# A change to a kernel

A Trainium2 kernel in raw Bass. Each change is traced through the code before it is run; then its result is given, and at the end why.

## The inputs

From the reference program:

~~~python
D_MODEL = 1024
BATCH = 1
SEQ = 128
DEPTH = 1
DEC_BATCH = 1
DEC_SEQ = 512
PAST_LEN = 128
GRID_W = 64
D_CONV = D_MODEL // 2
CONV_GROUPS = 8
CONV_WIDTH = 3
GLA_HEADS = 4
GLA_DV = (D_MODEL - D_CONV) // GLA_HEADS
GLA_DK = GLA_DV // 2
GLA_DK_TOT = GLA_HEADS * GLA_DK
GLA_DV_TOT = GLA_HEADS * GLA_DV
GLA_LOW_RANK = 16
GLA_TAU = 16.0
GLA_CHUNK = 64
N_EXPERTS = 16
EC_CAPACITY_FACTOR = 2
D_EXPERT = 1024
N_MOD = 6
EPS = 1e-6
SPLIT_SIZES = (D_CONV, D_CONV, D_CONV, GLA_DK_TOT, GLA_DK_TOT, GLA_DV_TOT, GLA_DV_TOT, 2 * GLA_LOW_RANK)
P_TOT = 3 * D_CONV + 2 * GLA_DK_TOT + 2 * GLA_DV_TOT + 2 * GLA_LOW_RANK
kernel_name = "hybrid_conv_gla_ec_moe_diffusion_step"
_drawn_inputs = setup_inputs
def setup_inputs(seed: int = 0) -> dict:
    key = jax.random.key(seed)
    ks = jax.random.split(key, 24)
    nrm = lambda k, shape, s: jax.random.normal(k, shape, jnp.float32) * s
    D = D_MODEL
    return {
        "x_prompt": nrm(ks[0], (BATCH, SEQ, D), 1.0),
        "x_sample": nrm(ks[1], (DEC_BATCH, DEC_SEQ, D), 1.0),
        "state_gla_fwd": nrm(ks[2], (DEC_BATCH, DEPTH, GLA_HEADS, GLA_DK, GLA_DV), 0.5),
        "state_gla_bwd": nrm(ks[3], (DEC_BATCH, DEPTH, GLA_HEADS, GLA_DK, GLA_DV), 0.5),
        "c": nrm(ks[4], (DEC_BATCH, D), 1.0),
        "c_ctx": nrm(ks[5], (D,), 1.0),
        "w_mod": nrm(ks[6], (DEPTH, D, N_MOD * D), 0.5 * D ** -0.5),
        "b_mod": nrm(ks[7], (DEPTH, N_MOD * D), 0.02),
        "g_norm1": 1.0 + nrm(ks[8], (DEPTH, D), 0.02),
        "g_norm2": 1.0 + nrm(ks[9], (DEPTH, D), 0.02),
        "w_in": nrm(ks[10], (DEPTH, D, P_TOT), D ** -0.5),
        "w_conv": nrm(ks[11], (DEPTH, CONV_WIDTH, D_CONV), CONV_WIDTH ** -0.5),
        "b_conv": nrm(ks[12], (DEPTH, D_CONV), 0.02),
        "w_a_up_f": nrm(ks[13], (DEPTH, GLA_LOW_RANK, GLA_DK_TOT), GLA_LOW_RANK ** -0.5),
        "b_a_f": 1.0 + nrm(ks[14], (DEPTH, GLA_DK_TOT), 0.5),
        "w_a_up_b": nrm(ks[15], (DEPTH, GLA_LOW_RANK, GLA_DK_TOT), GLA_LOW_RANK ** -0.5),
        "b_a_b": 1.0 + nrm(ks[16], (DEPTH, GLA_DK_TOT), 0.5),
        "g_gla_norm": 1.0 + nrm(ks[17], (DEPTH, GLA_HEADS, GLA_DV), 0.02),
        "w_out": nrm(ks[18], (DEPTH, D, D), D ** -0.5),
        "w_router": nrm(ks[19], (DEPTH, D, N_EXPERTS), D ** -0.5),
        "w_gate": nrm(ks[20], (DEPTH, N_EXPERTS, D, D_EXPERT), D ** -0.5),
        "w_up": nrm(ks[21], (DEPTH, N_EXPERTS, D, D_EXPERT), D ** -0.5),
        "w_down": nrm(ks[22], (DEPTH, N_EXPERTS, D_EXPERT, D), D_EXPERT ** -0.5),
        "g_final": 1.0 + nrm(ks[23], (D,), 0.02),
    }
def setup_inputs(seed=0):
    import zlib
    import numpy as np
    out = dict(_drawn_inputs(seed))
    spreads = {}
    factors = {'state_gla_fwd': 8.0,
     'state_gla_bwd': 8.0,
     'g_norm2': 7.779,
     'b_conv': 8.0,
     'g_gla_norm': 8.0,
     'g_final': 2.898}
    for name, (base, spread) in spreads.items():
        noise = np.random.default_rng([zlib.crc32(name.encode()), seed]).standard_normal(out[name].shape)
        drawn = base * np.exp(spread * noise) if base else spread * noise
        out[name] = __import__('jax').numpy.asarray(drawn.astype(out[name].dtype))
    for name, factor in factors.items():
        out[name] = (out[name] * factor).astype(out[name].dtype)
    return out
~~~

## The kernel

This version passes the check below. Parts that the changes do not touch are left out, as marked.

~~~python
from contextlib import ExitStack
import concourse.bass as bass
from concourse import mybir
F32 = mybir.dt.float32
F32R = mybir.dt.float32r
U32 = mybir.dt.uint32
I32 = mybir.dt.int32
ALU = mybir.AluOpType
ACT = mybir.ActivationFunctionType
AX = mybir.AxisListType
P = 128
D = 1024
KC = D // P
T_LAT, T_CTX = 512, 128
T = T_LAT + T_CTX
NT = T // P
HALF = T // 2
GRID_W = 64
CH = D // 2 // P
H, DK, DV = 4, 64, 128
# ... lines 21 to 24 left out
E = 16
CAP_L, CAP_C = 2 * T_LAT // E, 2 * T_CTX // E
SLOTS = CAP_L + CAP_C
NMOD = 6
# ... lines 29 to 36 left out
SLOT = 4 * D * 4
RING = 229368 // 32 * 32 - RING_SLOTS * SLOT
A_X = WORK
A_CONST = A_X + 20480
A_G2B = A_CONST + 3680
A_GFIN = A_G2B + 8192
# ... lines 43 to 47 left out
R_KD = R_QD + 10240
R_KST = R_KD + 10240
# ... lines 50 to 56 left out
W_XR = W_HI + 16384
# ... lines 58 to 74 left out
def first_phase_jobs():
    jobs = ["prm"] + [f"xT{t}" for t in range(NT)] + ["mod0", "mod2", "modT0", "modT2"]
    jobs += ["mod1", "mod3", "modT1", "modT3", "q0", "q1", "k0", "alow", "k1", "la0", "la1"]
    jobs += ["v0", "v1", "mod4", "v2", "mod9", "v3", "v4", "ks0", "ks1", "modT4", "modT9", "la2"]
    jobs += ["xc0", "mod5", "xc1", "mod10", "xc2", "modT5", "xc3", "modT10", "ks2"]
    jobs += ["xv0", "la3", "mod6", "xv1", "mod11", "xv2", "modT6", "xv3", "modT11", "ks3"]
# ... lines 81 to 92 stand in the diff
def claims_in_order():
    names = JOBS[:JOBS.index("mod1")] + OPENED
    names += [n for n in JOBS[JOBS.index("mod1"):JOBS.index("wo0")] if n not in OPENED and n not in LATE]
    return names + LATE + JOBS[JOBS.index("wo4") + 1:]
CLAIMS = claims_in_order()
def place_jobs():
    last = [None] * 4
    at = CLAIMS.index
# ... lines 101 to 103 left out
    for name in CLAIMS:
        free = [p for p in range(4) if ended(p)[0] < at(name)]
        pair = FORCED[name] if name in FORCED else min(free, key=ended)
        PAIR[name], BEFORE[name] = pair, last[pair]
# ... lines 108 to 125 left out
def job(name):
    return JOBS.index(name)
def build(nc, x_prompt, x_sample, s_fwd, s_bwd, c, c_ctx, w_mod, b_mod, g_norm1, g_norm2, w_in, w_conv, b_conv,
# ... lines 129 to 131 left out
    with ctx:
        def at(name, offset, shape, dt=F32):
            return nc.alloc_sbuf_tensor_at(name, shape, dt, offset=offset)
        def sem(name):
            return ctx.enter_context(nc.semaphore(name))
        const_next = [A_CONST]
        def small(name, shape, dt=F32):
            n = 4
            for s in shape[1:]:
                n *= s
            t = at(name, const_next[0], shape, dt)
            const_next[0] += (n + 31) // 32 * 32
            assert const_next[0] <= A_G2B
            return t
        x_sb = at("x_sb", A_X, [P, NT, D])
        ident = small("ident", [P, P])
        param = small("param", [P, R_ALL])
        mod = small("mod", [P, NMOD * KC, 2])
        scale1 = small("scale1", [P, KC, 2])
        scale2 = small("scale2", [P, KC, 2])
        eps_col = small("eps_col", [P, 1])
        one_col = small("one_col", [P, 1])
        eps2_col = small("eps2_col", [P, 1])
        rms = small("rms", [P, 6, NT])
        half_col = small("half_col", [P, 1])
        first_ctx = small("first_ctx", [CAP_C, 1], U32)
        hrms = small("hrms", [P, 6, H])
        dec = small("dec", [P, H, NCH])
        smax = small("smax", [P, 3, NT])
        gather_idx = small("gather_idx", [P, E], U32)
        row_l = small("row_l", [P, E], U32)
        row_c = small("row_c", [P, E], U32)
# ... lines 164 to 169 stand in the diff
        hT = at("hT", R_HLO, [P, KC, T])
        hT_lo = at("hT_lo", R_HLO, [P, KC, T], F32R)
        hT_hi = at("hT_hi", R_HT, [P, KC, T], F32R)
        states = at("states", A_X, [P, NCH, H, DV])
        u_sb = at("u_sb", R_U, [P, CH, T])
        og_sb = at("og_sb", R_U, [P, H, T])
        qd = at("qd", R_QD, [P, H, T])
        kd = at("kd", R_KD, [P, H, T])
        ksT = at("ksT", R_KST, [P, NT, H, P])
# ... lines 179 to 195 left out
        xr = at("xr", W_XR, [P, 2, D])
# ... lines 197 to 207 left out
        h2T = [at("h2T_0", A_GFIN, [P, KC, P]), at("h2T_1", RING + 4 * SLOT, [P, KC, P])]
# ... lines 209 to 228 left out
        probsT = at("probsT", RTK + 512, [E, T])
        probs_half = at("probs_half", RTK + 512, [48, 2 * P])
        merge = at("merge", RTK + 1536, [E, 4, CAP_L])
        topv_l = at("topv_l", RTK + 3072, [48, P])
        topv_c = at("topv_c", RTK + 3584, [E, P])
        topi_l = at("topi_l", RTK + 4096, [48, P], U32)
# ... lines 235 to 240 stand in the diff
        xs_square = at("xs_square", RING + 4 * SLOT, [P, 2, D])
        pairs = [ctx.enter_context(nc.psum_tensor(f"pair{i}", [P, 2 * 512], F32)) for i in range(4)]
        names = """job_done prm_in tail_in decay_in st_in const_ready mask_ready param_ready silu_ready o_root
            silu_zero decay_zero modrow_ready mod_sum mod_ready scale_ready ss_ready root_ready
# ... lines 245 to 251 stand in the diff
            left_in last_added last_ready last_sq last_sum last_root last_out tables_ready pad_ready
            fss_ready froot_ready gfin_in fin_ready fin_out fin_out_c finv_ready fin_scaled fin_pool""".split()
        (job_done, prm_in, tail_in, decay_in, st_in, const_ready, mask_ready, param_ready, silu_ready, o_root,
         silu_zero, decay_zero, modrow_ready, mod_sum, mod_ready, scale_ready, ss_ready, root_ready,
# ... lines 256 to 262 stand in the diff
         left_in, last_added, last_ready, last_sq, last_sum, last_root, last_out, tables_ready, pad_ready,
         fss_ready, froot_ready, gfin_in, fin_ready, fin_out, fin_out_c, finv_ready, fin_scaled, fin_pool) = [sem(n) for n in names]
        x_in = [sem(f"x_in{t}") for t in range(NT)]
        sums_back = [sem(f"sums_back{t}") for t in range(NT)]
        p1_full = [sem(f"p1_full{i}") for i in range(6)]
# ... lines 268 to 270 left out
        read_by = {"prm": [(param_ready, 1)], "alow": [(alow_ready, 1)], "pT": [(probsT_ready, 1)]}
        for i, u in enumerate(MOD_ORDER):
            read_by[f"mod{u}"] = [(modrow_ready, i + 1)]
            read_by[f"modT{u}"] = [(mod_sum, i + 1)]
        for t in range(NT):
            read_by[f"xT{t}"] = [(hT_low, t + 1), (hT_high, t + 1)]
            read_by[f"v{t}"] = [(v_sb_ready, t + 1)]
            read_by[f"att{t}"] = [(att_ready, 2 * (t + 1))]
            read_by[f"o{t}"] = [(o_sq, t + 1), (o_norm, t + 1)]
            read_by[f"oT{t}"] = [(yb_ready, t + 1)]
            read_by[f"wo{t}"] = [(wo_read, 2 * t + 2)]
# ... lines 282 to 287 stand in the diff
        read_by["pcT"] = [(idx_ready, 3)]
        for i, n in enumerate(("q0", "q1", "k0", "k1")):
            read_by[n] = [(qk_first, i + 1), (qk_second, i + 1)]
        for h in range(H):
            read_by[f"la{h}"] = [(abs_ready, h + 1), (min_ready, h + 1)]
            read_by[f"ks{h}"] = [(ksT_ready, h + 1)]
            read_by[f"og{h}"] = [(og_act, h + 1)]
        for j in range(CH):
            read_by[f"xc{j}"] = [(xc_ready, j + 1)]
            read_by[f"xv{j}"] = [(u_ready, j + 1)]
            read_by[f"xb{j}"] = [(ya_ready, j + 1)]
        for i in range(len(KV_PAIRS)):
            read_by[f"kv{i}"] = [(kv_ready, i + 1)]
        for v in range(2):
            read_by[f"g1_{v}"] = [(g1_ready, v + 1)]
            read_by[f"g2_{v}"] = [(g2_ready, v + 1)]
        def vec(t):
            return 0 if t < NT - 1 else 1
# ... lines 306 to 309 left out
        def claim(pe, name):
            if BEFORE[name]:
                for signal, value in read_by[BEFORE[name]]:
                    pe.wait_ge(signal, value)
            return pairs[PAIR[name]]
# ... lines 315 to 317 left out
        def result(eng, name):
            eng.wait_ge(job_done, job(name) + 1)
            return pairs[PAIR[name]]
# ... lines 321 to 333 left out
        def _(sp):
            def load_unit(n):
                name = UNITS[n]
                place, turns = unit_place(name)
                if turns:
                    last = max(i for i in range(n) if PLACES[i] == place)
                    sp.wait_ge(job_done, job(last_job(UNITS[last])) + 1)
# ... lines 341 to 352 left out
            for t in range(NT):
                src = x_sample[0, tile(t), :] if t < NT - 1 else x_prompt[0]
                sp.dma_start(x_sb[:, t, :], src).then_inc(x_in[t], 16)
# ... lines 356 to 360 left out
            for r in range(0, P, 2 * LR):
                sp.dma_start(w_decay[r:r + LR, :, 0:DK], w_a_up_f[0].rearrange("r (h d) -> r h d", d=DK)
                             ).then_inc(decay_in, 16)
                sp.dma_start(w_decay[r + LR:r + 2 * LR, :, DK:P], w_a_up_b[0].rearrange("r (h d) -> r h d", d=DK)
                             ).then_inc(decay_in, 16)
            sp.dma_start(w_router_sb[:, :, :], w_router[0].rearrange("(k p) n -> p k n", p=P)).then_inc(decay_in, 16)
# ... lines 367 to 377 left out
            sp.wait_ge(job_done, job("o4") + 1)
            for t in range(NT):
                src = x_sample[0, tile(t), :] if t < NT - 1 else x_prompt[0]
                sp.dma_start(x_sb[:, t, :], src).then_inc(x_in[t], 16)
            load_unit(UNITS.index("wo1"))
            def load_rows(n):
                e, u = divmod(n, 6)
                half = u // 2 if u < 4 else u - 4
                w = (w_gate, w_up)[u % 2] if u < 4 else w_down
                src = w[0, e, half * 512:(half + 1) * 512, :]
# ... lines 388 to 395 left out
            sp.wait_ge(yb_ready, NT)
            for n in range(3):
                load_rows(n)
            sp.wait_ge(wo_half, NT)
            load_rows(3)
            sp.wait_ge(job_done, job("wo4") + 1)
            load_rows(4)
            load_rows(5)
            sp.wait_ge(x2c_ready, 2)
            load_rows(6)
            sp.wait_ge(sums_in, 16 * (NT + 1))
            load_rows(7)
            sp.wait_ge(idx_ready, 3)
            load_rows(8)
            for n in range(TURNS, 6 * (E - 1)):
                load_later(n)
            sp.dma_start(gfin[:, :], g_final.partition_broadcast(P)).then_inc(gfin_in, 16)
            for n in range(6 * (E - 1), 6 * E):
                load_later(n)
            for t in range(NT):
# ... lines 416 to 420 left out
                sp.dma_start(x_sb[:, t, :], sum_l[tile(t), :] if t < NT - 1 else sum_c[0:P, :]).then_inc(sums_back[t], 16)
            for t in range(3):
                sp.wait_ge(fin_ready, t + 1)
                sp.dma_start(y_sample[0, tile(t), :], x_sb[:, t, :]).then_inc(fin_out, 16)
            sp.wait_ge(fin_pool, 1)
            sp.dma_start(y_sample[0, tile(3), :], x_sb[:, 3, :]).then_inc(fin_out, 16)
            sp.wait_ge(fin_pool, 2)
            sp.dma_start(y_prompt[0], x_sb[:, 4, :]).then_inc(fin_out_c, 16)
# ... lines 429 to 432 left out
        def _(pool):
# ... lines 434 to 462 left out
            pool.wait_ge(job_done, job("la3") + 1)
# ... lines 464 to 466 left out
            pool.wait_ge(job_done, job("o4") + 1)
# ... lines 468 to 470 left out
            pool.wait_ge(g1_ready, 2)
            for half in range(2):
                cols = slice(512 * half, 512 * half + 512)
                pool.wait_ge(wo4_read, half + 1)
                link(g.tensor_tensor(xr[:, 0, cols], xr[:, 0, cols], gate1b[:, 1, cols], ALU.mult))
                pool.wait_ge(x_in[NT - 1], 32)
                g.tensor_tensor(x_sb[:, NT - 1, cols], x_sb[:, NT - 1, cols], xr[:, 0, cols], ALU.add).then_inc(x2c_ready, 1)
# ... lines 478 to 484 left out
            g.tensor_tensor(rms[:, 5, c], rms[:, 3, c], rms[:, 4, c], ALU.mult).then_inc(rootc_ready, 1)
# ... lines 486 to 502 left out
            def add_rows(e):
# ... lines 504 to 506 left out
                g.indirect_dma_start(rows_l, bass.IndirectOffsetOnAxis(ap=row_l[:, e:e + 1], axis=0), y_l[:, e % 2, :], None,
                                     compute_op=ALU.add).then_inc(yl_added, 16)
# ... lines 509 to 511 left out
                g.indirect_dma_start(rows_c, bass.IndirectOffsetOnAxis(ap=row_c[:, e:e + 1], axis=0), y_c[:, e % 2, :], None,
                                     compute_op=ALU.add).then_inc(yc_added, 16)
# ... lines 514 to 528 left out
            for i, t in enumerate((3, 4)):
                pool.wait_ge(fin_scaled, i + 1)
                g.tensor_tensor(x_sb[:, t, :], x_sb[:, t, :], gfin[:, :], ALU.mult).then_inc(fin_pool, 1)
# ... lines 532 to 542 left out
        def _(act):
# ... lines 544 to 564 left out
            def mod_row(u):
                pp = result(act, f"mod{u}")
                i = MOD_ORDER.index(u)
                if i >= 2:
                    act.wait_ge(job_done, job(f"modT{MOD_ORDER[i - 2]}") + 1)
                a.activation(mod_rows[:, i % 2, :], pp[:, 0:512], ACT.Copy).then_inc(modrow_ready, 1)
# ... lines 571 to 573 left out
            for t in range(NT):
                act.wait_ge(x_in[t], 16)
# ... lines 576 to 579 left out
            a.activation(rms[:, 2, :], rms[:, 0, :], ACT.Sqrt, bias=eps_col[:, 0:1]).then_inc(root_ready, 1)
# ... lines 581 to 586 left out
            def split_hi(name, j):
                place, turns = unit_place(name)
                act.wait_ge(p1_full[place], 16 * (turns + 1))
                if name[:2] == "wo":
                    act.wait_ge(job_done, job(f"xb{j}" if name == "wo0" else "xb3") + 1)
                elif name == "qk":
                    act.wait_ge(job_done, job("mod2") + 1)
                else:
                    act.wait_ge(job_done, job(CHUNK_JOBS[CHUNK_UNITS[CHUNK_UNITS.index(name) - 1]][j]) + 1)
                a.activation(rounded(name)[:, :, tile(j)], p1w[place][:, :, tile(j)], ACT.Copy).then_inc(whi_ready, 1)
            def modulated(k):
                for v, cols in enumerate((slice(0, T_LAT), slice(T_LAT, T))):
                    ins = a.activation(hT[:, k, cols], hT[:, k, cols], ACT.Identity, bias=mod[:, k, v:v + 1],
                                       scale=scale1[:, k, v:v + 1])
                ins.then_inc(raw_odd, 1)
            def tokens_hi(k):
                act.wait_ge(raw_odd if k % 2 else raw_even, k // 2 + 1)
                a.activation(hT_hi[:, k, :], hT[:, k, :], ACT.Copy).then_inc(hT_hi_ready, 1)
            act.wait_ge(hT_low, NT)
            act.wait_ge(hT_high, NT)
            act.wait_ge(scale_ready, 1)
# ... lines 608 to 619 left out
            act.wait_ge(scale_ready, 2)
# ... lines 621 to 629 left out
            def decay(h):
# ... lines 631 to 637 left out
                a.activation(work_b[:, :], work_b[:, :], ACT.Ln, bias=one_col[:, 0:1]).then_inc(softplus_ready, 1)
                act.wait_ge(cum_ready, 2 * (h + 1))
                a.activation(work_a[:, :], work_b[:, :], ACT.Exp, scale=1.0 / TAU).then_inc(exp_b_ready, 1)
                a.activation(work_d[:, :], work_b[:, :], ACT.Exp, scale=-1.0 / TAU).then_inc(exp_mb_ready, 1)
                a.activation(dec[0:DK, h, :], work_b[0:DK, C - 1:T:C], ACT.Exp, scale=1.0 / TAU)
                a.activation(dec[DK:P, h, :], work_b[DK:P, 0:T:C], ACT.Exp, scale=1.0 / TAU).then_inc(dec_ready, 1)
                act.wait_ge(diff_ready, h + 1)
                a.activation(work_a[:, :], work_a[:, :], ACT.Exp, scale=1.0 / TAU).then_inc(exp_d_ready, 1)
# ... lines 646 to 649 left out
            def values(t):
                pp = result(act, f"v{t}")
                a.activation(v_sb[:, t, :], pp[:, 0:512], ACT.Copy).then_inc(v_sb_ready, 1)
            def conv_input(j):
                pp = result(act, f"xc{j}")
                a.activation(split(u_sb[:, j, :]), halves(pp), ACT.Copy).then_inc(xc_ready, 1)
# ... lines 656 to 685 left out
            def centre_tap(j):
                act.wait_ge(u_ready, j + 1)
                a.activation(yT[:, j, :], u_sb[:, j, :], ACT.Identity,
                             scale=param[:, R_CONV + CH + j:R_CONV + CH + j + 1],
                             bias=param[:, R_BCONV + j:R_BCONV + j + 1]).then_inc(conv_mid, 1)
# ... lines 691 to 706 left out
            def gate_row(name, v, dst, ready):
                pp = result(act, name)
                a.activation(dst[:, v, :], pp[:, :], ACT.Copy).then_inc(ready, 1)
# ... lines 710 to 735 left out
            def o_square(t):
                pp = result(act, f"o{t}")
                if t:
                    act.wait_ge(o_norm, t)
# ... lines 740 to 744 left out
                a.activation(hrms[:, 2, :], hrms[:, 0, :], ACT.Sqrt, bias=eps2_col[:, 0:1]).then_inc(o_root, 1)
            def mixed_hi(t):
                act.wait_ge(yb_ready, t + 1)
                act.wait_ge(ya_ready, CH)
                act.wait_ge(job_done, job("o4" if t < 2 else f"wo{t - 2}") + 1)
                a.activation(yT_hi[:, t % 2, :, :], yT[:, :, tile(t)], ACT.Copy).then_inc(yThi_ready, 1)
# ... lines 751 to 760 left out
            gate_row("g1_0", 0, gate1b, g1_ready)
            gate_row("g1_1", 1, gate1b, g1_ready)
            for j in range(4):
                split_hi("wo1", j)
            def second_norm(t):
                act.wait_ge(x2_ready, 2 * t + 2)
                square_sum(t)
                act.wait_ge(ss_ready, NT + t + 1)
                a.activation(rms[:, 2, t:t + 1], rms[:, 0, t:t + 1], ACT.Sqrt, bias=eps_col[:, 0:1]).then_inc(root_ready, 1)
            def store_rows(t):
                act.wait_ge(xr_ready, NT + t + 1)
                act.dma_start(hn[tile(t), :], xr[:, t % 2, :]).then_inc(hn_out[t % 2], 16)
                act.dma_start(sum_l[tile(t), :], x_sb[:, t, :]).then_inc(sums_in, 16)
            def h2_turn(t, half=0):
# ... lines 775 to 796 stand in the diff
                act.wait_ge(*((wo_half, NT) if half == 0 else (job_done, job("wo4") + 1)))
                a.activation(xr[:, 0, cols], pp[:, cols], ACT.Copy).then_inc(wo4_read, 1)
            act.wait_ge(smax_ready, 1)
            a.activation(probs[:, 0:NT - 1, :], probs[:, 0:NT - 1, :], ACT.Exp).then_inc(exp_ready, 1)
            act.wait_ge(hn_out[0], 32)
            act.wait_ge(job_done, job("x2T2") + 1)
            ctx_half(0)
            ctx_half(1)
            act.wait_ge(x2c_ready, 2)
            square_sum(NT - 1)
            act.wait_ge(rootc_ready, 1)
            a.activation(xr[:, 0, :], x_sb[:, NT - 1, :], ACT.Copy, scale=rms[:, 5, NT - 1:NT]).then_inc(xrc_ready, 1)
            h2_turn(NT - 1)
            h2_turn(NT - 1, 1)
            act.dma_start(hn[tile(NT - 1), :], xr[:, 0, :]).then_inc(hn_out[0], 16)
            act.dma_start(sum_c[0:P, :], x_sb[:, NT - 1, :]).then_inc(sums_in, 16)
            act.dma_start(sum_c[P:P + PAD, :], x_sb[0:PAD, NT - 1, :]).then_inc(sums_in, 16)
            act.wait_ge(smax_ready, 2)
            a.activation(probs[:, NT - 1, :], probs[:, NT - 1, :], ACT.Exp).then_inc(exp_ready, 1)
            def first_tokens():
                for kk in range(KC):
                    act.wait_ge(*((xTp_first, 1) if kk < KC // 2 else (xTp_done, 1)))
                    ins = a.activation(xT[:, 0, kk, 0:CAP_L], xT_ps(kk)[:, 0:CAP_L], ACT.Identity,
                                       bias=mod[:, 3 * KC + kk, 0:1], scale=scale2[:, kk, 0:1])
                    ins.then_inc(xT_first if kk < KC - 1 else xT_lat, 1)
            def tokens(e, k):
                act.wait_ge(xTp_done, e + 1)
                for kk in range(KC):
                    ins = a.activation(xT[:, k % 2, kk, 0:CAP_L], xT_ps(kk)[:, 0:CAP_L], ACT.Identity,
                                       bias=mod[:, 3 * KC + kk, 0:1], scale=scale2[:, kk, 0:1])
                ins.then_inc(xT_lat, 1)
            def final_squares(lo, hi):
                for t in range(lo, hi):
# ... lines 830 to 832 left out
                    a.activation(xs_square[:, t % 2, :], x_sb[:, t, :], ACT.Square, scale=D ** -0.5,
                                 accum_out=rms[:, 0, t:t + 1]).then_inc(fss_ready, 1)
            def expert(e, k):
# ... lines 836 to 843 left out
                else:
                    final_squares(3, NT)
                    act.wait_ge(fss_ready, NT)
                    a.activation(rms[:, 2, :], rms[:, 0, :], ACT.Sqrt, bias=eps_col[:, 0:1]).then_inc(froot_ready, 1)
                    act.wait_ge(finv_ready, 1)
                    for t in (3, 4):
                        a.activation(x_sb[:, t, :], x_sb[:, t, :], ACT.Copy, scale=rms[:, 5, t:t + 1]).then_inc(fin_scaled, 1)
# ... lines 851 to 863 left out
        def _(dve):
# ... lines 865 to 885 left out
            def mean_square(cols, ready):
                v.tensor_scalar(rms[:, 1, cols], rms[:, 0, cols], 1.0 / D, EPS, ALU.mult, ALU.add).then_inc(ready, 1)
# ... lines 888 to 904 left out
            def modulation(u):
# ... lines 906 to 908 left out
                v.tensor_reduce(mod[:, cols, :], src, AX.X, ALU.add).then_inc(mod_sum, 1)
                dve.wait_ge(mod_sum, MOD_ORDER.index(u) + 1)
                v.tensor_tensor(mod[:, cols, :], mod[:, cols, :],
                                param[:, R_BMOD + 4 * u:R_BMOD + 4 * u + 4].unsqueeze(2).to_broadcast([P, 4, 2]),
                                ALU.add).then_inc(mod_ready, 1)
            def scales(dst, chunk, g_row, u, lo, hi):
                dve.wait_ge(mod_ready, u)
                v.scalar_tensor_tensor(out=dst[:, lo:hi, :], in0=mod[:, chunk + lo:chunk + hi, :], scalar=1.0,
                                       in1=param[:, g_row + lo:g_row + hi].unsqueeze(2).to_broadcast([P, hi - lo, 2]),
                                       op0=ALU.add, op1=ALU.mult).then_inc(scale_ready, 1)
            dve.wait_ge(root_ready, 1)
            inverse_of(rms, slice(0, NT), EPS)
            for t in range(NT):
                v.tensor_scalar(xn[:, t, :], x_sb[:, t, :], rms[:, 5, t:t + 1], None, ALU.mult).then_inc(xr_ready, 1)
# ... lines 923 to 938 left out
            dve.wait_ge(scale_ready, 1)
# ... lines 940 to 963 left out
            dve.wait_ge(scale_ready, 2)
# ... lines 965 to 973 left out
            def decay(h):
                pp = result(dve, f"la{h}")
                dve.wait_ge(abs_ready, h + 1)
                v.tensor_scalar(split(work_a[:, :]), halves(pp), param[:, R_BA + h:R_BA + h + 1], 0.0,
                                ALU.add, ALU.min).then_inc(min_ready, 1)
# ... lines 979 to 981 left out
                v.tensor_tensor_scan(work_b[0:DK, :], scan_mask[0:DK, :], work_a[0:DK, :], 0.0,
                                     ALU.mult, ALU.add).then_inc(cum_ready, 1)
                v.tensor_tensor_scan(work_b[DK:P, ::-1], scan_mask[DK:P, ::-1], work_a[DK:P, ::-1], 0.0,
                                     ALU.mult, ALU.add).then_inc(cum_ready, 1)
# ... lines 986 to 997 left out
                if h >= 2:
                    dve.wait_ge(job_done, job(f"ks{h - 2}") + 1)
# ... lines 1000 to 1071 left out
            def state(n, d):
                rows = slice(0, DK) if d == 0 else slice(DK, P)
# ... lines 1074 to 1115 left out
            def att_mask(t):
                pp = result(dve, f"att{t}")
                if t >= 2:
                    dve.wait_ge(job_done, job(f"o{t - 2}") + 1)
# ... lines 1120 to 1125 left out
            def head_norm(t):
# ... lines 1127 to 1129 left out
                if t:
                    dve.wait_ge(job_done, job(f"oT{t - 1}") + 1)
                v.tensor_tensor(heads(norm_r[:, :]), heads(pp[:, 0:512]),
                                hrms[:, 5, :].unsqueeze(2).to_broadcast([P, H, DV]), ALU.mult).then_inc(o_norm, 1)
            def gated(t):
                pp = result(dve, f"oT{t}")
                dve.wait_ge(og_ready, H)
                v.tensor_tensor(yT[:, CH:KC, tile(t)], heads(pp[:, 0:512]), og_sb[:, :, tile(t)], ALU.mult
                                ).then_inc(yb_ready, 1)
# ... lines 1139 to 1162 left out
            split_lo("wo0", 2)
# ... lines 1164 to 1168 left out
            head_norm(4)
            gated_conv(3)
            split_lo("wo0", 3)
            mixed_lo(0)
            gated(4)
            mixed_lo(1)
# ... lines 1175 to 1199 stand in the diff
                    v.tensor_tensor(xr[:, t % 2, cols], pp[:, cols], gate1b[:, vec(t), cols], ALU.mult
# ... lines 1201 to 1217 stand in the diff
                dve.wait_ge(lg_ready, hi)
                link(v.tensor_reduce(smax[:, 0, tiles], logits[:, tiles, :], AX.X, ALU.max))
                v.tensor_tensor(probs[:, tiles, :], logits[:, tiles, :],
                                smax[:, 0, tiles].unsqueeze(2).to_broadcast([P, hi - lo, E]), ALU.subtract
                                ).then_inc(smax_ready, 1)
                dve.wait_ge(exp_ready, turn)
                link(v.tensor_reduce(smax[:, 1, tiles], probs[:, tiles, :], AX.X, ALU.add))
                link(v.reciprocal(smax[:, 2, tiles], smax[:, 1, tiles]))
                v.tensor_tensor(probs[:, tiles, :], probs[:, tiles, :],
                                smax[:, 2, tiles].unsqueeze(2).to_broadcast([P, hi - lo, E]), ALU.mult
                                ).then_inc(probs_ready, 1)
                pp = result(dve, ("pT", "pTc")[turn - 1])
# ... lines 1230 to 1243 left out
            def merge_halves():
# ... lines 1245 to 1251 left out
                v.tensor_tensor(selr[:, 4, 0:CAP_L], merge[:, 2, :], merge[:, 1, :], ALU.add).then_inc(selr_ready, 1)
# ... lines 1253 to 1259 left out
            dve.wait_ge(job_done, job("wo4") + 1)
            v.memset(xT[:, :, :, SLOTS:96], 0.0).then_inc(xT_zero, 1)
            pp = result(dve, "ixT")
            v.tensor_copy(gather_idx[0:CAP_L, :], pp[0:CAP_L, 0:E]).then_inc(idx_ready, 1)
            dve.wait_ge(selr_ready, 1)
            for b in range(2):
                v.tensor_scalar(selr[:, 0, b * CAP_L:(b + 1) * CAP_L], selr[:, 4, 0:CAP_L], 2.0, float(b), ALU.mult, ALU.add)
# ... lines 1267 to 1272 stand in the diff
            dve.wait_ge(selr_ready, 1)
            dve.wait_ge(job_done, job("ixT") + 1)
            v.tensor_scalar(selr[:, 4, CAP_L:SLOTS], topi_c[:, 0:CAP_C], float(T_LAT), None, ALU.add
                            ).then_inc(selr_ready, 1)
            for b in range(4):
                v.tensor_scalar(selr[:, 2, 32 * b:32 * b + CAP_C], topi_c[:, 0:CAP_C], 4.0, float(b), ALU.mult, ALU.add)
            v.tensor_copy(four(selr[:, 3, :])[:, :, 0:CAP_C],
                          topv_c[:, 0:CAP_C].unsqueeze(1).to_broadcast([E, 4, CAP_C])).then_inc(selr_ready, 1)
            pp = result(dve, "ixTc")
            v.tensor_copy(first_ctx[:, :], pp[0:CAP_C, E:E + 1])
            v.tensor_copy(gather_idx[CAP_L:SLOTS, :], pp[CAP_L:SLOTS, 0:E]).then_inc(idx_ready, 1)
            pp = result(dve, "pcT")
# ... lines 1285 to 1288 left out
            def tokens(e, k):
# ... lines 1290 to 1296 left out
                v.tensor_tensor(dst, src, by(scale2[:, :, 1:2]), ALU.mult).then_inc(xT_ctx, 1)
                dve.wait_ge(xT_ctx, 2 * e + 1)
                v.tensor_tensor(dst, dst, by(mod[:, 3 * KC:4 * KC, 1:2]), ALU.add).then_inc(xT_ctx, 1)
# ... lines 1300 to 1332 left out
            def last_sums(kind):
# ... lines 1334 to 1336 left out
                v.tensor_tensor(y[:, (E - 1) % 2, :], y[:, (E - 1) % 2, :], left[:, :], ALU.add).then_inc(last_added, 1)
# ... lines 1338 to 1367 left out
            dve.wait_ge(g2_ready, 2)
# ... lines 1369 to 1377 left out
        def _(pe):
            mm, turn = nc.tensor.matmul, nc.tensor.transpose
# ... lines 1380 to 1384 left out
            def end(ins, name):
                assert JOBS[done[0]] == name, (JOBS[done[0]], name)
                done[0] += 1
                ins.then_inc(job_done, 1)
            def turn_params():
                pe.wait_ge(prm_in, 160)
                pe.wait_ge(const_ready, 1)
                pp = claim(pe, "prm")
                end(turn(pp[:, 0:R_ALL], param_rows[:, :], ident[0:R_ALL, 0:R_ALL]), "prm")
            def mod_products(u):
                w = unit_wait(f"mod{u}")
                pe.wait_ge(silu_ready, 1)
                pp = claim(pe, f"mod{u}")
                for k in range(KC):
                    g = 32 * (k % 4)
                    ins = mm(pp[g:g + 32, 0:512], silu_c[:, k, :], w[:, k, :], start=k < 4, stop=k >= 4)
                end(ins, f"mod{u}")
            def mod_turn(u):
                i = MOD_ORDER.index(u)
                pe.wait_ge(modrow_ready, i + 1)
                pp = claim(pe, f"modT{u}")
# ... lines 1406 to 1411 stand in the diff
                for k in range(KC):
                    ins = turn(pp[:, tile(k)], rows[:, tile(k)], ident[:, :])
                end(ins, name)
            def passes(w_hi_part, w_lo_part, tokens_hi_part, tokens_lo_part):
                return ((w_hi_part, tokens_hi_part), (w_hi_part, tokens_lo_part), (w_lo_part, tokens_hi_part))
            def project(name, unit, j):
                pe.wait_ge(wlo_ready, SPLITS.index((unit, j)) + 1)
                pp = claim(pe, name)
                end(project_rows(pp, unit, j, range(KC)), name)
            def project_rows(pp, unit, j, rows):
                lo = w_lo[unit_place(unit)[0]]
                for k in rows:
                    for i, (w, h) in enumerate(passes(w_hi[:, k, tile(j)], lo[:, k, tile(j)], hT_hi[:, k, :],
                                                      hT_lo[:, k, :])):
                        for s in range(2):
                            ins = mm(pp[:, s * 512:s * 512 + HALF], w, h[:, s * HALF:(s + 1) * HALF],
# ... lines 1428 to 1440 left out
            def log_decay(h):
                pe.wait_ge(alow_ready, 1)
                pe.wait_ge(decay_in, 144)
# ... lines 1444 to 1562 left out
            def turn_heads(t):
                pe.wait_ge(o_norm, t + 1)
# ... lines 1565 to 1609 left out
            pe.wait_ge(mod_ready, 7)
            gate_rows(1, 2 * KC, 0)
            gate_rows(1, 2 * KC, 1)
            def output_projection(t, half, rows=range(KC)):
                pe.wait_ge(yTlo_ready, t + 1)
                pe.wait_ge(wlo_ready, SPLITS.index((f"wo{half}", 3)) + 1)
                pp = claim(pe, f"wo{t}") if half == 0 and rows[0] == 0 else pairs[PAIR[f"wo{t}"]]
                for k in rows:
                    for i, (w, y) in enumerate(passes(wo_hi[half][:, k, :], w_lo[half][:, k, :],
                                                      yT_hi[:, t % 2, k, :], yT_lo[:, k, tile(t)])):
                        ins = mm(pp[:, half * 512:(half + 1) * 512], y, w, start=k == 0 and i == 0,
                                 stop=k == KC - 1 and i == 2)
                if rows[-1] == KC - 1:
                    if half == 1:
                        end(ins, f"wo{t}")
                    else:
                        ins.then_inc(wo_half, 1)
            def router(t):
                pe.wait_ge(h2_low, t + 1)
# ... lines 1629 to 1654 stand in the diff
                for i, t in enumerate(tiles):
                    if i < 2:
                        ins = turn(pp[0:E, tile(i)], probs[:, t, :], ident[:, :])
                    else:
                        ins = mm(pp[32:32 + E, tile(i - 2)], probs[:, t, :], ident[:, :], start=True, stop=True)
                end(ins, name)
            def turn_indices(name, turns):
                pe.wait_ge(selr_ready, turns)
                pp = claim(pe, name)
                ins = turn(pp[:, 0:E], selr[:, 4, :], ident[0:E, 0:E])
                if turns == 2:
                    ins = turn(pp[0:CAP_C, E:2 * E], selr[:, 4, CAP_L:SLOTS], ident[0:E, 0:E])
                end(ins, name)
            def turn_choice():
                pe.wait_ge(selr_ready, 3)
                pp = claim(pe, "pcT")
                for q in range(4):
                    ins = turn(pp[:, q * E:(q + 1) * E], selr[:, q, :], ident[0:E, 0:E])
                end(ins, "pcT")
            turn_probs("pT", 1, range(NT - 1))
            def keep_warm(name, count):
                pp = claim(pe, name)
                for _ in range(count):
# ... lines 1678 to 1685 stand in the diff
            pe.wait_ge(mod_ready, 12)
            keep_warm("pTc", 8)
            turn_probs("pTc", 2, (NT - 1,))
            keep_warm("ixTc", 8)
            def turn_tokens(e, k):
                pe.wait_ge(xs_full[k % 2], 16 * (e // 2 + 1))
# ... lines 1692 to 1694 left out
                for kk in range(KC):
                    ins = turn(xT_ps(kk), xs[:, k % 2, tile(kk)], ident[0:SLOTS, 0:SLOTS])
                ins.then_inc(xTp_done, 1)
            def turn_first_rows(kk, rows):
                return turn(xT_ps(kk)[:, rows], xs[rows, 0, tile(kk)], ident[rows, rows])
# ... lines 1700 to 1814 left out
~~~

## The check

Each version is built for the chip and then run in the instruction-level simulator with its race detector on. The run must end, and the outputs must be finite and agree with the reference within bounds. A version can fail by a data race, a semaphore race, a deadlock, NaN or inf, wrong values, a read of memory that it has not written, or a refusal by the build. The simulator fills memory that was never written with NaN and refuses most reads of bytes that still belong to an earlier tile.

## Change 1, to the kernel above

~~~diff
--- before.py
+++ after.py
@@ -81,12 +81,12 @@
     jobs += ["og0", "mod7", "kv0", "kv1", "og1", "kv2", "kv3", "og2", "modT7", "kv4", "og3"]
     jobs += ["xb0", "mod8", "att0", "att1", "xb1", "modT8", "o0", "att2", "o1", "oT0", "att3", "xb2"]
     jobs += ["oT1", "o2", "att4", "o3", "oT2", "o4", "oT3", "xb3", "oT4", "g1_0", "g1_1"]
-    jobs += ["wo0", "wo1", "x2T0", "wo2", "lg0", "x2T1", "lg1", "wo3", "x2T2", "x2T3", "lg2", "lg3", "pT", "wo4", "x2T4", "ixT", "lg4", "pTc", "ixTc", "pcT", "g2_0", "g2_1"]
+    jobs += ["rb", "rbT", "wo0", "wo1", "x2T0", "x2T1", "lg0", "wo2", "lg1", "x2T2", "wo3", "lg2", "x2T3", "lg3", "pT", "wo4", "x2T4", "ixT", "lg4", "pTc", "ixTc", "pcT", "g2_0", "g2_1"]
     return jobs
 KV_PAIRS = [(0, 7), (1, 6), (2, 5), (3, 4), (8, 9)]
 JOBS = first_phase_jobs()
 OPENED = ["q0", "q1", "k0"]
-LATE = ["wo0", "wo1", "wo2", "x2T0", "lg0", "x2T1", "wo3", "lg1", "x2T2", "wo4", "x2T3", "lg2", "lg3", "pT"]
+LATE = ["wo0", "rbT", "wo1", "x2T0", "wo2", "x2T1", "lg0", "lg1", "wo3", "x2T2", "lg2", "wo4", "x2T3", "lg3", "pT"]
 HELD = {"q0": "modT3", "q1": "modT3", "k0": "modT3", "wo4": "pT"}
 FORCED = {"x2T4": 1, "ixT": 0, "lg4": 3, "pTc": 1, "ixTc": 3, "pcT": 1, "g2_0": 3, "g2_1": 1}
 PAIR, BEFORE = {}, {}
@@ -164,6 +164,8 @@
         gain = small("gain", [P, 2, E])
         last = small("last", [P, 6, 2])
         logits = small("logits", [P, NT, E])
+        shifted = small("shifted", [2, E])
+        shift_rows = small("shift_rows", [P, 2, E])
         w_router_sb = small("w_router_sb", [P, KC, E])
         gate2b = at("gate2b", A_G2B, [P, 2, D])
         gfin = at("gfin", A_GFIN, [P, D])
@@ -235,6 +237,7 @@
         topi_c = at("topi_c", RTK + 4608, [E, P], U32)
         selr = at("selr", RTK + 5120, [E, 5, P])
         pad_rows = at("pad_rows", RTK + 7680, [E, P])
+        w_scaled = at("w_scaled", R_KST + 8192, [P, KC, 2, E])
         hn = nc.dram_tensor("hn", [T, D], F32, kind="Internal").ap()
         sum_l = nc.dram_tensor("sum_l", [T_LAT, D], F32, kind="Internal").ap()
         sum_c = nc.dram_tensor("sum_c", [T_CTX + PAD, D], F32, kind="Internal").ap()
@@ -245,7 +248,7 @@
             xr_ready hT_low hT_high raw_even raw_odd hT_hi_ready hT_ready whi_ready wlo_ready yThi_ready yTlo_ready alow_ready qk_first qk_second abs_ready min_ready softplus_ready cum_ready
             exp_b_ready exp_mb_ready dec_ready diff_ready exp_d_ready ks_ready ksT_ready v_sb_ready xc_ready
             u_ready conv_mid conv_ready ya_ready og_act og_ready kv_ready state_step att_ready o_sq o_norm
-            yb_ready g1_ready g2_ready wo_half wo_read x2_ready h2_low h2_high lg_ready exp_ready
+            yb_ready g1_ready g2_ready wscaled_ready rb_ready rbT_ready wo_half wo_read x2_ready h2_low h2_high lg_ready exp_ready
             smax_ready probs_ready probsT_ready selr_ready idx_ready wo4_read x2c_ready rootc_ready xrc_ready xs_ctx xTc_done xTp_first xT_first state_out fin_state dve_chain act_chain
             pool_chain gu_used dl_done d_used xTp_done xT_lat xT_ctx xT_zero gul_done silu_lat silu_ctx act_l_ready
             act_c_ready aTp_l aTp_c aT_ready aTc_ready yl_ready yc_ready yl_added yc_added sums_in
@@ -256,7 +259,7 @@
          xr_ready, hT_low, hT_high, raw_even, raw_odd, hT_hi_ready, hT_ready, whi_ready, wlo_ready, yThi_ready, yTlo_ready, alow_ready, qk_first, qk_second, abs_ready, min_ready, softplus_ready, cum_ready,
          exp_b_ready, exp_mb_ready, dec_ready, diff_ready, exp_d_ready, ks_ready, ksT_ready, v_sb_ready, xc_ready,
          u_ready, conv_mid, conv_ready, ya_ready, og_act, og_ready, kv_ready, state_step, att_ready, o_sq,
-         o_norm, yb_ready, g1_ready, g2_ready, wo_half, wo_read, x2_ready, h2_low, h2_high, lg_ready,
+         o_norm, yb_ready, g1_ready, g2_ready, wscaled_ready, rb_ready, rbT_ready, wo_half, wo_read, x2_ready, h2_low, h2_high, lg_ready,
          exp_ready, smax_ready, probs_ready, probsT_ready, selr_ready, idx_ready, wo4_read, x2c_ready, rootc_ready, xrc_ready, xs_ctx, xTc_done, xTp_first, xT_first, state_out, fin_state, dve_chain,
          act_chain, pool_chain, gu_used, dl_done, d_used, xTp_done, xT_lat, xT_ctx, xT_zero, gul_done, silu_lat, silu_ctx,
          act_l_ready, act_c_ready, aTp_l, aTp_c, aT_ready, aTc_ready, yl_ready, yc_ready, yl_added, yc_added, sums_in,
@@ -282,6 +285,8 @@
             read_by[f"x2T{t}"] = [(h2_low, t + 1), (h2_high, t + 1)]
             read_by[f"lg{t}"] = [(lg_ready, t + 1)]
         read_by["wo4"] = [(wo4_read, 2)]
+        read_by["rb"] = [(rb_ready, 1)]
+        read_by["rbT"] = [(rbT_ready, 1)]
         read_by["pTc"] = [(probsT_ready, 2)]
         read_by["ixT"] = [(idx_ready, 1)]
         read_by["ixTc"] = [(idx_ready, 2)]
@@ -775,22 +780,15 @@
                 pp = result(act, f"x2T{t}")
                 if t >= 2:
                     act.wait_ge(job_done, job(f"lg{t - 2}") + 1)
-                for k in range(KC // 2 * half, KC // 2 * half + KC // 2):
-                    ins = a.activation(h2T[t % 2][:, k, :], pp[:, k * P:(k + 1) * P], ACT.Identity,
-                                       bias=mod[:, 3 * KC + k, vec(t):vec(t) + 1],
-                                       scale=scale2[:, k, vec(t):vec(t) + 1])
-                ins.then_inc((h2_low, h2_high)[half], 1)
-            act.wait_ge(scale_ready, 3)
+                rows = slice(KC // 2 * half, KC // 2 * half + KC // 2)
+                a.activation(h2T[t % 2][:, rows, :], pp[:, 512 * half:512 * half + 512].rearrange("p (k n) -> p k n", n=P),
+                             ACT.Copy).then_inc((h2_low, h2_high)[half], 1)
             for t in range(NT - 1):
-                if 1 <= t < NT - 2:
-                    h2_turn(t - 1)
+                second_norm(t)
                 if t + 2 < NT:
                     mixed_hi(t + 2)
-                second_norm(t)
-                if t == NT - 2:
-                    h2_turn(t - 1)
                 store_rows(t)
-            h2_turn(NT - 2)
+                h2_turn(t)
             def ctx_half(half):
                 pp = pairs[PAIR["wo4"]]
                 cols = slice(512 * half, 512 * half + 512)
@@ -1175,25 +1173,30 @@
             for j in range(4):
                 split_lo("wo1", j)
             dve.wait_ge(g1_ready, 2)
+            dve.wait_ge(job_done, job("oT4") + 1)
+            dve.wait_ge(scale_ready, 3)
+            dve.wait_ge(decay_in, 144)
+            for i in range(2):
+                ins = v.tensor_tensor(w_scaled[:, :, i, :], w_router_sb[:, :, :],
+                                      scale2[:, :, i:i + 1].to_broadcast([P, KC, E]), ALU.mult)
+            ins.then_inc(wscaled_ready, 1)
+            pp = result(dve, "rb")
+            v.tensor_copy(shifted[:, :], pp[0:2, 0:E]).then_inc(rb_ready, 1)
             def high_chunks(t):
                 pp = result(dve, f"x2T{t}")
                 if t >= 2:
                     dve.wait_ge(job_done, job(f"lg{t - 2}") + 1)
-                for k in range(KC // 2, KC):
-                    ins = v.tensor_scalar(h2T[t % 2][:, k, :], pp[:, k * P:(k + 1) * P],
-                                          scale2[:, k, vec(t):vec(t) + 1], mod[:, 3 * KC + k, vec(t):vec(t) + 1],
-                                          ALU.mult, ALU.add)
-                ins.then_inc(h2_high, 1)
+                v.tensor_copy(h2T[t % 2][:, KC // 2:, :], pp[:, 512:1024].rearrange("p (k n) -> p k n", n=P)
+                              ).then_inc(h2_high, 1)
             def router_row(t):
                 pp = result(dve, f"lg{t}")
-                v.tensor_copy(logits[:, t, :], pp[:, 0:E]).then_inc(lg_ready, 1)
-            dve.wait_ge(scale_ready, 3)
+                v.scalar_tensor_tensor(out=logits[:, t, :], in0=pp[:, 0:E], scalar=rms[:, 5, t:t + 1],
+                                       in1=shift_rows[:, vec(t), :], op0=ALU.mult, op1=ALU.add).then_inc(lg_ready, 1)
             for t in range(NT - 1):
+                pp = pairs[PAIR[f"wo{t}"]]
+                dve.wait_ge(x_in[t], 32)
                 if t >= 2:
                     dve.wait_ge(hn_out[t % 2], 16 * (t // 2))
-                    dve.wait_ge(job_done, job(f"x2T{t - 2}") + 1)
-                pp = pairs[PAIR[f"wo{t}"]]
-                dve.wait_ge(x_in[t], 32)
                 for half in range(2):
                     cols = slice(512 * half, 512 * half + 512)
                     dve.wait_ge(*((wo_half, t + 1) if half == 0 else (job_done, job(f"wo{t}") + 1)))
@@ -1201,17 +1204,21 @@
                                     ).then_inc(wo_read, 1)
                     dve.wait_ge(wo_read, 2 * t + half + 1)
                     v.tensor_tensor(x_sb[:, t, cols], x_sb[:, t, cols], xr[:, t % 2, cols], ALU.add).then_inc(x2_ready, 1)
-                if 1 <= t < NT - 1:
-                    high_chunks(t - 1)
+                if t == 0:
+                    pp = result(dve, "rbT")
+                    v.tensor_copy(shift_rows[:, :, :], pp[:, 0:2 * E].rearrange("p (v e) -> p v e", v=2)
+                                  ).then_inc(rbT_ready, 1)
                 if t + 2 < NT:
                     mixed_lo(t + 2)
+                if t == NT - 2:
+                    high_chunks(t)
                 dve.wait_ge(root_ready, t + 2)
                 inverse_of(rms, slice(t, t + 1), EPS)
                 normalise(t)
-                if t >= 2:
-                    router_row(t - 2)
-            high_chunks(NT - 2)
-            router_row(NT - 3)
+                if t < NT - 2:
+                    high_chunks(t)
+                if t:
+                    router_row(t - 1)
             router_row(NT - 2)
             def softmax(lo, hi, turn):
                 tiles = slice(lo, hi)
@@ -1267,6 +1274,7 @@
                 v.tensor_tensor(selr[:, 1, b * CAP_L:(b + 1) * CAP_L], topv_l[0:E, 0:CAP_L], merge[:, 0, :], ALU.max)
             dve.wait_ge(pad_ready, 1)
             v.tensor_copy(selr[:, 2, :], pad_rows[:, :])
+            dve.wait_ge(rootc_ready, 1)
             router_row(NT - 1)
             softmax(NT - 1, NT, 2)
             largest(probsT[:, T_LAT:T], CAP_C, topv_c, topi_c)
@@ -1406,6 +1414,23 @@
                 for j in range(4):
                     ins = turn(pp[:, tile(j)], mod_rows[:, i % 2, tile(j)], ident[:, :])
                 end(ins, f"modT{u}")
+            def turn_tile(t):
+                pe.wait_ge(*((x2_ready, 2 * t + 2) if t < NT - 1 else (x2c_ready, 2)))
+                turn_rows(f"x2T{t}", NT, x_sb[:, t])
+            def shift_products():
+                pe.wait_ge(mod_ready, 10)
+                pe.wait_ge(decay_in, 144)
+                pp = claim(pe, "rb")
+                for k in range(KC):
+                    ins = mm(pp[0:2, 0:E], mod[:, 3 * KC + k, :], w_router_sb[:, k, :], start=k == 0, stop=k == KC - 1)
+                end(ins, "rb")
+            def shift_spread():
+                pe.wait_ge(rb_ready, 1)
+                pp = claim(pe, "rbT")
+                for i in range(2):
+                    ins = mm(pp[:, i * E:(i + 1) * E], ident[0:2, i:i + 1].to_broadcast([2, P]), shifted[:, :],
+                             start=True, stop=True)
+                end(ins, "rbT")
             def turn_rows(name, ready, rows):
                 pe.wait_ge(xr_ready, ready)
                 pp = claim(pe, name)
@@ -1629,26 +1654,30 @@
                 pe.wait_ge(h2_high, t + 1)
                 pp = claim(pe, f"lg{t}")
                 for k in range(KC):
-                    ins = mm(pp[:, 0:E], h2T[t % 2][:, k, :], w_router_sb[:, k, :], start=k == 0, stop=k == KC - 1)
+                    ins = mm(pp[:, 0:E], h2T[t % 2][:, k, :], w_scaled[:, k, vec(t), :], start=k == 0, stop=k == KC - 1)
                 end(ins, f"lg{t}")
+            shift_products()
             output_projection(0, 0)
+            shift_spread()
             output_projection(1, 0)
             output_projection(0, 1)
             output_projection(1, 1)
+            turn_tile(0)
             output_projection(2, 0)
-            turn_rows("x2T0", NT + 1, xr[:, 0])
+            turn_tile(1)
+            pe.wait_ge(wscaled_ready, 1)
+            router(0)
             output_projection(2, 1)
-            router(0)
-            turn_rows("x2T1", NT + 2, xr[:, 1])
+            router(1)
             output_projection(3, 0)
-            router(1)
+            turn_tile(2)
             output_projection(3, 1)
-            turn_rows("x2T2", NT + 3, xr[:, 0])
-            output_projection(4, 0, range(5))
-            turn_rows("x2T3", NT + 4, xr[:, 1])
             router(2)
+            output_projection(4, 0, range(1))
+            turn_tile(3)
+            output_projection(4, 0, range(1, 2))
             router(3)
-            output_projection(4, 0, range(5, KC))
+            output_projection(4, 0, range(2, KC))
             def turn_probs(name, turns, tiles):
                 pe.wait_ge(probs_ready, turns)
                 pp = claim(pe, name)
@@ -1678,8 +1707,7 @@
                     mm(pp[:, 0:P], ident[:, :], ident[:, :], start=True, stop=True)
             output_projection(4, 1)
             keep_warm("x2T4", 6)
-            pe.wait_ge(xrc_ready, 1)
-            turn_rows("x2T4", NT + 4, xr[:, 0])
+            turn_tile(4)
             keep_warm("ixT", 8)
             turn_indices("ixT", 1)
             router(4)
~~~

### Trace

1. Hunks, in order.
 - Job lists: `rb` and `rbT` added; `x2T*`, `lg*`, `wo*` reordered in `JOBS` and `LATE`.
 - Constants: `shifted` and `shift_rows` added.
 - `w_scaled` at `R_KST + 8192`, 8·2·16·4 = 1024 bytes.
 - Semaphores `wscaled_ready`, `rb_ready`, `rbT_ready`, and `read_by` entries for `rb` and `rbT`.
 - ScalarE: `h2_turn` becomes a plain copy of a PSUM half; the `scale_ready` 3 wait goes; the loop is reordered.
 - VectorE: builds `w_scaled`, copies `shifted` and `shift_rows`; `high_chunks` becomes a copy; `router_row` applies `rms[:, 5]` and the shift; the `x2T{t-2}` wait goes.
 - VectorE context tile: new wait `rootc_ready`.
 - TensorE: `turn_tile`, `shift_products`, `shift_spread`; router uses `w_scaled`; the order of products changes; `pe.wait_ge(xrc_ready, 1)` goes.

2. Job order. TensorE ends `rb`, `rbT`, `wo0`, `wo1`, `x2T0`, `x2T1`, `lg0`, `wo2`, `lg1`, `x2T2`, `wo3`, `lg2`, `x2T3`, `lg3`, `pT`, `wo4`. The list in `JOBS` is the same, so the assertion in `end` holds. Claims run `wo0`, `rbT`, `wo1`, `x2T0`, `wo2`, `x2T1`, `lg0`, `lg1`, `wo3`, `x2T2`, `lg2`, `wo4`, `x2T3`, `lg3`, `pT`, matching `LATE`. The body of `ended` is left out, so exact pairs are not derived.

3. Constant space in bytes: ident 512, mod 384, scales 128, three columns 96, rms 128, half 32, first_ctx 32, hrms 96, dec 160 (10 chunks), smax 64, three index tables 192, gain 128, last 64, logits 320, shifted 64, shift_rows 128, router 512. That is 3040. `param` is the turn of `R_ALL` rows, at most 128, so at most 512. The sum is at most 3552, under 3680.

4. `w_scaled` storage. It covers `ksT` tile 4, heads 0 and 1 (8192 to 9216 of 10240). VectorE waits `job("oT4") + 1`, later than every `ks` and `kv` job. Other buffers near there are defined in lines left out; the printed lines show no conflict.

5. Does `pe.wait_ge(mod_ready, 10)` cover the shift chunk? `mod[:, 24:32]` is units 6 and 7. Job order gives 0, 2, 1, 3, 4, 9, 5, 10, 6, 11, 7, 8, so unit 7 is eleventh and 10 falls short by itself. However, the third `scales` call needs unit 8, the twelfth. Lines 1170 to 1174 plus the diff show no such call after `head_norm(4)`, so VectorE passes its `dve.wait_ge(mod_ready, u)` before that. `head_norm(4)` raises `o_norm` to 5, which `turn_heads(4)` waits for before `rb`. The low count is therefore covered by this chain, given that the unseen call waits for 12.

6. Shift operands. `rb`: [128,2] stationary, [128,16] moving, out `pp[0:2, 0:E]`. `rbT`: `ident[0:2, i:i+1]` broadcast to [2,128] against `shifted` [2,16] yields row i on every partition. The second start clears written-bits only, and nothing accumulates afterwards, so the first 16 columns keep their data. `decay_in` 144 is nine loads: eight of `w_decay` and the router.

7. Values. (x·scale2)·W·rms + shift·W equals the old normalised and modulated product. `router_row` has one PSUM tensor input, with an SBUF scalar and SBUF `in1`, which is legal for VectorE. `shift_rows` is written at t = 0 and first read in `router_row(0)` at t = 1, after several waited VectorE and TensorE steps.

8. Deadlock? t = 0: `rb` ends, VectorE copies `shifted`, TensorE does `wo0` half 0, `rbT`, both second halves; VectorE adds, raising `x2_ready` to 2; ScalarE norms, then `mixed_hi(2)`; `x2T0` needs only `x2_ready` 2. t = 1: `x2_ready` 4 allows `x2T1`, then `lg0` on `h2_low`/`h2_high` 1, before VectorE reads `lg0`. t = 3: VectorE `mixed_lo` is past its range, `high_chunks(3)` needs `x2T3`, which needs `x2_ready` 8, already raised. No cycle appears.

9. PSUM banks in `h2_turn`/`high_chunks`: ScalarE takes columns 0 to 511, VectorE 512 to 1023, separate banks. For t = 4 ScalarE takes both halves.

10. Removed wait on `x2T{t-2}`: it kept `xr[:, t % 2]` until TensorE had read it. TensorE now reads `x_sb`, and `hn_out[t % 2]` still protects the store's read. At t = 2 that is 16, at t = 3 also 16. This removal is covered.

11. Removed wait on `xrc_ready`: what else did it order? ScalarE issues `a.activation(xr[:, 0, :], x_sb[:, NT - 1, :], ...).then_inc(xrc_ready, 1)`, then `h2_turn(NT - 1)` and its second half, then `act.dma_start(hn[tile(NT - 1), :], xr[:, 0, :])`. Formerly TensorE waited `xrc_ready` before `x2T4`, and `h2_turn` waits for job `x2T4`. That gave the store a completed write through TensorE.

12. Now `turn_tile(4)` waits `(x2c_ready, 2)` and `xr_ready` NT, both possible before the activation starts. `h2_turn(4)` waits job `x2T4` and `lg2`; neither follows the activation. The printed ScalarE stream has no wait on `xrc_ready`, nor on `h2_low` or `h2_high`, before the store.

13. Could ScalarE's own order close it? The Trainium skill's PSUM page says the sequencer waits for earlier instructions to be dispatched, not completed. Its DMA page puts any needed wait on the issuing sequencer, while the data is moved by separate DMA engines. The contrasting `store_rows` has an explicit `xr_ready` wait. FIFO issue of the activations therefore does not order the DMA read of `xr[:, 0, :]` after the write. The other two stores there read `x_sb`, completed under `x2c_ready` 2.

14. `router_row(4)` reads `rms[:, 5, 4]` from Pool; the added `rootc_ready` wait orders it. ScalarE's dropped `scale_ready` 3 is replaced through `wscaled_ready` on TensorE and the later token jobs.

15. Weighing: shapes, job order, space and values hold up. The certain loss is the link from the write of the context row in `xr` to its store into `hn`. The forecast is that the race detector reports that SBUF write against the DMA read, whatever the actual timing delivers.

Verdict before the run: it fails with a data race (chance of passing: 9 in 100).

### Result

The version failed with a data race.

~~~text
RaceCondition: Single-core race (core 0)
READ(xr_108) without proper synchronization with prior op WRITE(xr_108) which is Activation instruction #214, but this READ is only synchronized with Activation instructions through #213. The current op is SDMA packets on HWDGE queue of Activation (qActDynamicHW) engines 0,1,2,3,4,5,6,7,8,9,10,11,12,13,14,15 (#13 on engine 0).
Prior Instruction I-1199 : ACT Activation wait:S[rootc_ready]>=1 out=[dt.float32@xr_108_set:[[2048, 128], [1, 1024]]] in=[dt.float32@x_sb_49_set+4096:[[5120, 128], [1, 1024]], 0, dt.float32@rms_58_set+29:[[30, 128], [1, 1]], 0] func=ActivationFunctionType.Copy  update:S[xrc_ready]++1
Current Instruction I-1206 : ACT DMACopy out=[dt.float32@hn_set+524288:[[1024, 128], [1, 1024]]] in=[dt.float32@xr_108_set:[[2048, 128], [1, 1024]]] queue=qActDynamicHW mode=Copy oob_is_err=True cce_op=AluOpType.bypass single_packet=False ant_dge_precooked=True  update:S[hn_out0]+=16
~~~

## Trying a fix

Step 12 found this fault. I-1199 is the Copy into `xr[:, 0, :]` that raises `xrc_ready`; I-1206 is the `hn` store, synchronized through Activation #213 while the write is #214. ScalarE must wait for `xrc_ready` 1 directly before the store; TensorE no longer reads `xr`.

~~~diff
--- before.py
+++ after.py
@@ -807,4 +807,5 @@
             h2_turn(NT - 1)
             h2_turn(NT - 1, 1)
+            act.wait_ge(xrc_ready, 1)
             act.dma_start(hn[tile(NT - 1), :], xr[:, 0, :]).then_inc(hn_out[0], 16)
             act.dma_start(sum_c[0:P, :], x_sb[:, NT - 1, :]).then_inc(sums_in, 16)
~~~

The new wait makes ScalarE see the completed Copy before it issues the store. Its only printed increment comes from an earlier instruction in the same stream, so count 1 is reachable and no cycle arises. The remaining risk is a second fault hidden behind this one: the lifetime of `w_scaled`, which `lg4` reads late, rests on left-out buffer definitions, as do the later uses of the ring. The single missing link weighs more. Chance of passing: 85 in 100.

The patched version failed with a data race.

~~~text
RaceCondition: Single-core race (core 0)
READ(w_scaled_157) without proper synchronization with prior op WRITE(ring6_128) that updates w_full6 to 16, but this READ only waited on w_full6 >= 0. The prior op is SDMA packets on HWDGE queue of SP (qSPDynamicHW) engines 0,1,2,3,4,5,6,7,8,9,10,11,12,13,14,15 (#55 on engine 0).
Prior Instruction I-241 :  SP DMACopy wait:S[x2c_ready]>=2 out=[dt.float32@ring6_128_set:[[4096, 128], [1024, 4], [1, 1024]]] in=[dt.float32@in_w_gate_set+1048576:[[1024, 128], [131072, 4], [1, 1024]]] queue=qSPDynamicHW mode=Copy oob_is_err=True cce_op=AluOpType.bypass single_packet=False ant_dge_precooked=True  update:S[w_full6]+=16
[cut]
~~~

### A second try, on top of the first

The first fault is gone; another that it hid now shows. Instruction I-241, on the SP queue, waits `x2c_ready` 2 and writes `ring6_128`, raising `w_full6`; a read of `w_scaled_157` waited on `w_full6` only to 0. The message is cut before the current instruction. The two buffers share bytes, which step 4 could not see. `router(0)` to `router(3)` end before `wo4`, and Pool raises `x2c_ready` only after `wo4`, so the reader is `router(4)`. `turn_tile(4)` waits for that same count, so `load_rows(6)` may land before `lg4` reads its weights. The new `w_scaled[:, k, vec(t), :]` operand set it off. The load must wait for `lg4`; moving the buffer instead would need space among left-out definitions.

~~~diff
--- before.py
+++ after.py
@@ -408,4 +408,5 @@
             load_rows(5)
             sp.wait_ge(x2c_ready, 2)
+            sp.wait_ge(job_done, job("lg4") + 1)
             load_rows(6)
             sp.wait_ge(sums_in, 16 * (NT + 1))
~~~

The load now follows the last matmul that reads `w_scaled`, and loads 7 and 8 follow it in SP's order. No cycle shows: `lg4` needs tile copies, `ixT` and earlier jobs, none of which needs row 6, and load 8 already waits for `idx_ready` 3, which comes after `lg4`. The remaining risk is that `w_scaled` also reaches into ring slot 5, loaded after `wo4`, or another buffer; the message names only slot 6. Chance of passing: 83 in 100.

The patched version passed the check.

The run confirms that the two waits together pass the check; on a chip the patched version was not run. No run tested the second wait alone. The patch cures both races. It gives up starting `load_rows(6)` before `lg4` ends, and the `x2c_ready` wait before it is now redundant, since `x2T4` has it. "only after `wo4`" holds for count 2; count 1 needs `wo4_read` 1. For the store, `pe.wait_ge(xrc_ready, 1)` before `turn_tile(4)` would also do.

## Why change 1 failed

The deciding rule is in two pages of the Trainium skill, PSUM and DMA: issue order on an engine is not completion, and DMA engines wait on no semaphore themselves. Before the change, the wait on TensorE passed the completed write back to ScalarE through job `x2T4`.

The second fault falls under another rule: a load into reused bytes has to wait for the last instruction of a compute engine that reads what stands there. Before the change, those bytes held nothing that the router still read.

By the first rule a chip could store stale or partial `xr` rows to `hn`, from which wrong context tokens could follow through reads of `hn` that stand in left-out lines (not run); whether the timing does so is not shown.

The trace in hindsight. Steps 11 to 13 decided the first race. Step 4 checked the earlier users of the `w_scaled` bytes and not the later weight loads, and the second run showed the clash, so step 15's "space" does not hold up. The trace named no second fault. The recounts agree: 3040 bytes without `param`, unit 7 eleventh among the modulation jobs, and 16 as the `hn_out` wait at both t = 2 and t = 3. Step 2's pairs and step 5's unseen `scales` call rested on left-out lines; the patched version kept the job lists and the `mod_ready` count of 10 and passed, which supports both.

To carry over. When a change drops a wait, for instance because its reader now uses another buffer, list every later access that the wait also ordered through other engines, above all a DMA issued from the queue of the engine that wrote the buffer: issue order there is not completion. When it places a new buffer in reused bytes, check the next writer against the last reader as well as the earlier users.
